# A change to a kernel

A Trainium2 kernel in raw Bass. Each change is traced through the code before it is run; then its result is given, and at the end why.

## The inputs

From the reference program:

~~~python
D_MODEL = 1024
BATCH = 1
SEQ = 1024
DEPTH = 2
GRID_W = 64
CTX_LEN = 256
F32 = jnp.float32
ALPHA = (2.0 * DEPTH) ** 0.25
BETA = (8.0 * DEPTH) ** -0.25
LN_EPS = 1e-5
NORM_EPS = 1e-6
NEG = -1e30
GLA_HEADS = 4
GLA_DK = 64
GLA_DV = 128
GLA_RANK = 16
GLA_TAU = 16.0
GLA_CHUNK = 64
NA_HEADS = 8
NA_DH = 64
NA_KH = 8
NA_KW = 16
ML_HEADS = 4
ML_DQK = 64
ML_DV = 128
ML_CHUNK = 64
SW_HEADS = 8
SW_KV_HEADS = 2
SW_DH = 64
SW_WINDOW = 128
SW_BLOCK = 128
ROPE_BASE = 10000.0
GLA_W = GLA_HEADS * GLA_DV
NA_W = NA_HEADS * NA_DH
ML_W = ML_HEADS * ML_DV
SW_W = SW_HEADS * SW_DH
EVEN_SPLITS = (GLA_HEADS * GLA_DK, GLA_HEADS * GLA_DK, GLA_W, GLA_W, 2 * GLA_RANK, NA_W, NA_W, NA_W, NA_W)
ODD_SPLITS = (ML_HEADS * ML_DQK, ML_HEADS * ML_DQK, ML_W, ML_W, 4 * ML_HEADS, SW_W, SW_KV_HEADS * SW_DH, SW_KV_HEADS * SW_DH, SW_W)
EVEN_IN = sum(EVEN_SPLITS)
ODD_IN = sum(ODD_SPLITS)
EVEN_OUT = GLA_W + NA_W
ODD_OUT = ML_W + SW_W
N_EVEN = (DEPTH + 1) // 2
N_ODD = DEPTH // 2
def setup_inputs(seed: int = 0) -> dict:
    key = jax.random.key(seed)
    ks = jax.random.split(key, 20)
    def nrm(k, shape, scale):
        return jax.random.normal(k, shape, F32) * scale
    ml_base = jnp.stack([jnp.full((ML_HEADS,), -1.0, F32), jnp.linspace(3.0, 6.0, ML_HEADS, dtype=F32)])
    return {
        'x': nrm(ks[0], (BATCH, SEQ, D_MODEL), 1.0),
        'c': nrm(ks[1], (BATCH, D_MODEL), 1.0),
        'ctx': nrm(ks[2], (BATCH, CTX_LEN, D_MODEL), 1.0),
        'c_ctx': nrm(ks[3], (D_MODEL,), 1.0),
        'w_ada': nrm(ks[4], (DEPTH, D_MODEL, 3 * D_MODEL), 0.5 * D_MODEL ** -0.5),
        'b_ada': nrm(ks[5], (DEPTH, 3 * D_MODEL), 0.02),
        'ln_g': 1.0 + nrm(ks[6], (DEPTH, D_MODEL), 0.02),
        'ln_b': nrm(ks[7], (DEPTH, D_MODEL), 0.02),
        'w_in_even': nrm(ks[8], (N_EVEN, D_MODEL, EVEN_IN), D_MODEL ** -0.5),
        'w_out_even': nrm(ks[9], (N_EVEN, EVEN_OUT, D_MODEL), BETA * EVEN_OUT ** -0.5),
        'gla_gate_w': nrm(ks[10], (N_EVEN, 2, GLA_RANK, GLA_HEADS * GLA_DK), GLA_RANK ** -0.5),
        'gla_gate_b': 2.0 + nrm(ks[11], (N_EVEN, 2, GLA_HEADS * GLA_DK), 0.1),
        'gla_norm_g': 1.0 + nrm(ks[12], (N_EVEN, GLA_W), 0.02),
        'na_rpb': nrm(ks[13], (N_EVEN, NA_HEADS, 2 * NA_KH - 1, 2 * NA_KW - 1), 0.1),
        'w_in_odd': nrm(ks[14], (N_ODD, D_MODEL, ODD_IN), D_MODEL ** -0.5),
        'w_out_odd': nrm(ks[15], (N_ODD, ODD_OUT, D_MODEL), BETA * ODD_OUT ** -0.5),
        'ml_gate_b': ml_base[None, None] + nrm(ks[16], (N_ODD, 2, 2, ML_HEADS), 0.1),
        'ml_norm_g': 1.0 + nrm(ks[17], (N_ODD, ML_W), 0.02),
        'sw_sink': nrm(ks[18], (N_ODD, SW_HEADS), 0.5),
    }
def setup_inputs(seed=0):
    import zlib
    import numpy as np
    out = dict(_drawn_inputs(seed))
    spreads = {}
    factors = {'ctx': 3.936,
     'c_ctx': 3.433,
     'b_ada': 6.716,
     'gla_gate_w': 4.282,
     'gla_gate_b': 8.0,
     'gla_norm_g': 38.57,
     'na_rpb': 64.0,
     'ml_norm_g': 60.042,
     'sw_sink': 64.0}
    for name, (base, spread) in spreads.items():
        noise = np.random.default_rng([zlib.crc32(name.encode()), seed]).standard_normal(out[name].shape)
        drawn = base * np.exp(spread * noise) if base else spread * noise
        out[name] = jnp.asarray(drawn.astype(out[name].dtype))
    for name, factor in factors.items():
        out[name] = (out[name] * factor).astype(out[name].dtype)
    return out
~~~

## The kernel

This version passes the check below. Parts that the changes do not touch are left out, as marked.

~~~python
from collections import namedtuple
from contextlib import ExitStack
import numpy as np
import concourse.bass as bass
from concourse import mybir
ALU = mybir.AluOpType
ACT = mybir.ActivationFunctionType
AX_X = mybir.AxisListType.X
F32 = mybir.dt.float32
P = 128
D = 1024
KT = D // P
LAT = 1024
CTX = 256
T = CTX + LAT
NT = T // P
CT = CTX // P
# ... lines 18 to 22 left out
CHUNK = 64
GRID_W = 64
ROWS = LAT // GRID_W
DH = 64
QSCALE = DH ** -0.5
NEG = -1e30
# ... lines 29 to 42 left out
BIAS = _off
VW = 129
VG = 8 * 3 + CT
GATE_ROWS = 64
WBUFS = 5
# ... lines 48 to 50 left out
FAST = (((0, 256), (512, 256)), ((CTX, 192), (CTX + 384, 192)))
NORMS = ([(0, 512), (512, 512), (LAST, 256)], [(0, 0), (CTX, 384), (CTX + 384, 384), (LAST, 256)])
# ... lines 53 to 59 stand in the diff
SEL_AT = 2 * LAT
GATES_AT = SEL_AT + 12 * P
GATES_SUM_AT = GATES_AT + 32 * KT
TABLES_W = GATES_SUM_AT + P
COLS = {}
# ... lines 65 to 91 left out
        lo, hi = max(t - 1, 2), min(t + 2, NT)
        nk, ctx_first = (hi - lo) * P, t == NT - 1
        bias = 0 if ctx_first else CTX + (lo - (t - 1)) * P
# ... lines 95 to 102 left out
GATE_ORDER = [0, 1, 2, 9, 3, 8, 4, 7, 5, 6]
# ... lines 104 to 107 left out
class Slot:
    pass
def interleave(main, filler):
    out, done, other = [], 0, 0
# ... lines 112 to 137 left out
    slots, passed, done, out = sum(not marked or s[0] == "gap" for s in main), 0, 0, []
# ... lines 139 to 166 left out
def paced(l, ci, head, centre, square, scale, following=0.8):
# ... lines 168 to 175 left out
        bank, stage = Slot(), Slot()
# ... lines 177 to 187 left out
def attention(l, fills, others):
# ... lines 189 to 208 left out
    out, at = [], 0
    for j in range(4):
        last = j == 3
        to = len(steps) if last else (j + 1) * per
        weave = interleave if l else alternate
        out += weave([s for step in steps[at:to] for s in step], fills[j])
        at = to
        if not last:
            to = (j + 1) * per + 3
# ... lines 218 to 220 left out
def scans(l, fills):
# ... lines 222 to 228 left out
    out, main = [], []
    for x in range(2 * NT + 3):
        if x in (NT, NT + 3):
            out += interleave(main, fills[x > NT])
# ... lines 233 to 238 stand in the diff
            main += [("lin_chunk", two, 0), ("lin_inside", two)]
        if one:
# ... lines 241 to 268 left out
        first, middle, second, third = (Slot() for _ in range(4))
# ... lines 270 to 299 left out
    out, at, used = [], 0, 0
    for n, e in enumerate(ends):
        out += products[at:e]
        at = e
# ... lines 304 to 307 left out
ROW_PARTS = ((0, CTX + 512), (CTX + 512, T))
# ... lines 309 to 345 left out
    last = attention(1, [rq[1], rq[2], rq[3], gates[7]], gates[4:7])
# ... lines 347 to 349 left out
        at = last.index(("top", ("att", 1, j, i), unit_of(("att", 1, j, i)), 1)) + 1
# ... lines 351 to 373 left out
        at = {"mm": 5, "rope": 5, "ada": 3, "ada_turn": 3, "lin_turn": 2, "rows_turn": 2, "vgather": 3, "gates": 3, "gates_sum": 3, "fast": 5}.get(st[0])
# ... lines 375 to 389 left out
BANK_OF, FORMER, BANK_TURN, BEFORE_ATT = {}, {}, {0: -1, 1: -2}, {}
# ... lines 391 to 399 left out
WEIGHT_AT = {k: n for n, k in enumerate(PLAN)}
# ... lines 401 to 420 left out
def before(uid, n=1):
# ... lines 422 to 433 left out
TURN_FORMER = turn_banks()
def turned_by(uid, hh):
    return max(g for g, group in enumerate(turn_groups(unit_of(uid))) for item in group if item and item[0] == hh)
class Counts:
    def __init__(self, known, sems):
        self.known, self.sems, self.now, self.new = known, sems, {}, {}
    def up(self, name, *keys, by=1):
        self.now[name] = self.now.get(name, 0) + by
        for key in keys:
# ... lines 443 to 445 left out
    def at(self, key):
        name, value = self.known[key] if self.known is not None else ("vector_done", 1)
        return self.sems[name], value
    def last(self, name):
        return self.sems[name], self.now[name]
# ... lines 451 to 454 left out
def build(nc, a, known):
    with ExitStack() as stack:
        def sb(name, shape):
            return stack.enter_context(nc.sbuf_tensor(name, shape, F32))
        def bank(name, n=1):
# ... lines 460 to 462 left out
        at, up = c.at, c.up
# ... lines 464 to 470 left out
        tables = sb("tables", [P, max(TABLES_W, 2 * BIAS)])
# ... lines 472 to 474 left out
        work = sb("work", [P, 4100 + 2 * T + P + 512])
        gate_w = sb("gate_w", [P, 512])
# ... lines 477 to 483 stand in the diff
        mixed = bank("mixed", 3)
        SCB = mixed[:, 512:1536]
        turned = bank("turned", 2)
        TP = [turned[:, 0:512], turned[:, 512:1024]]
        OV = mixed[:, 0:512]
        AV = TP[1][:, 0:P]
        MI = mixed[:, 512:1024]
        PJ = [bank("proj0"), mixed[:, 1024:1536], SC[:, 0:512], SC[:, 512:1024], MI, OV]
        def const(name):
            o, n = CONST[name]
            return consts[:, o:o + n]
# ... lines 495 to 497 left out
        ident = const("ident")
        def pq(slot):
            return pair[:, slot, 0:T]
        def pk(slot):
            return pair[:, slot, T:2 * T]
        def pv(slot):
            return pair[:, slot, 2 * T:2 * T + NT * 2 * VW].rearrange("p (t h w) -> p t h w", t=NT, h=2)
# ... lines 505 to 510 left out
        def lin_slot(l, p):
            return pair_slot(("ml" if l else "gla", p))[0]
# ... lines 513 to 555 left out
        def wait_bank(pe, u):
            former = FORMER[u]
            if former is None:
                return
            if isinstance(former, tuple):
                pe.wait_ge(*at(("softmax_dve", ("att", former[1], 3, N_UNITS[former[1]] - 1))))
            else:
# ... lines 563 to 575 stand in the diff
            o = t * 512 + d * 256 + p * P
# ... lines 577 to 584 stand in the diff
        def outs_of(l):
            vw = VW if l else P
            return SC[:, :].rearrange("p (h n) -> p h n", h=2)[:, :, 0:2 * vw].rearrange("p h (x w) -> p h x w", x=2)
        def both_tiles(ap, q):
# ... lines 589 to 596 stand in the diff
        osum = [work[:, 26 * P + 2 * VW:26 * P + 2 * VW + 512], work[:, 6788:7300]]
        x_stage = [work[:, o:o + 512] for o in (0, 512, 5120, 5632)]
# ... lines 599 to 601 left out
        def two(ap):
            return ap.rearrange("p (h n) -> p h n", h=2)
        def y_tiles(q):
            lo, hi = q["t"]
# ... lines 606 to 665 left out
        def step_before(q, first=0, by=1):
            n = q["p"] * (NT - first) + q["i"] - first - by
            return None if n < 0 else (q["l"], n // (NT - first), n % (NT - first) + first)
# ... lines 669 to 779 left out
        def _(pe):
            def done(ins, *keys):
                ins.then_inc(*up("tensor_done", *keys))
# ... lines 783 to 927 left out
                done(nc.tensor.matmul(PJ[BANK_OF[u]][:, 0:n], const("perm"), vstage[:, stage % 2, 0:n], start=True,
                                      stop=True), ("proj", u))
# ... lines 930 to 970 left out
            def s_ptrans(uid, unit, g):
                former = TURN_FORMER[(uid, g)]
                if former:
                    pe.wait_ge(*at(("pt", *former)))
# ... lines 975 to 1004 left out
            def s_gate0(t):
                if t == 0:
                    pe.wait_ge(*at(("filled_lr",)))
                    pe.wait_ge(*at(("loaded", "consts")))
                    for w in ("q", "k"):
                        pe.wait_ge(*at(("filled", "gla", 0, w)))
                x = GATE_ORDER.index(t)
                if x >= 2:
                    pe.wait_ge(*at(("g", GATE_ORDER[x - 2])))
                done(nc.tensor.matmul(SC[:, x % 2 * 512:x % 2 * 512 + 512], kvT[0:97, t * P:(t + 1) * P], gate_w[0:97, :],
                                      start=True, stop=True), ("gate", t))
            def s_lin_scale(q):
                l, p, i = q["l"], q["p"], q["i"]
# ... lines 1018 to 1077 stand in the diff
                done(last, ("attend", l, p, i))
            def s_lin_inside(q):
# ... lines 1080 to 1082 left out
                pe.wait_ge(*at(("attend_done", l, p, i)))
                pe.wait_ge(*at(("lin_o", l, p, i, 0)))
                for h in range(2):
                    for x, t in enumerate(q["t"]):
                        o = (2 * h + x) * CHUNK
# ... lines 1088 to 1105 stand in the diff
                if q["wanted"]:
                    if n:
                        pe.wait_ge(*at(("inside", l, p, i)))
                    elif step_before(q, first_wanted(l)):
                        pe.wait_ge(*at(("lin_read", *step_before(q, first_wanted(l)))))
                    for x, d in enumerate(q["d"]):
                        half = n if d == 0 else 1 - n
                        o = x * P + half * CHUNK
                        for h in range(2):
                            r = slice(h * DH, (h + 1) * DH)
# ... lines 1116 to 1122 stand in the diff
                    half = n if d == 0 else 1 - n
                    r = slice(half * CHUNK, (half + 1) * CHUNK)
                    for h in range(2):
                        o = x * P + h * DH
                        last = nc.tensor.matmul(TP[half][h * DH:(h + 1) * DH, P:P + vw], buf(q, "kd")[r, o:o + DH],
                                                pv(slot)[r, t, h, 0:vw], start=True, stop=True)
                done(last, ("update", l, p, i, n))
            def s_lin_turn(q, u):
# ... lines 1131 to 1137 left out
            def s_rows_turn(t, u):
# ... lines 1139 to 1142 left out
                for n, (x, k) in enumerate((x, k) for x in (t, t + 1) for k in (0, 6, 7)):
                    last = nc.tensor.transpose(PJ[BANK_OF[u]][:, n * GATE_ROWS:(n + 1) * GATE_ROWS],
                                               yT[0:GATE_ROWS, k, x * P:(x + 1) * P],
                                               ident[0:GATE_ROWS, 0:GATE_ROWS])
                done(last, ("proj", u))
# ... lines 1148 to 1154 stand in the diff
                if s[0] in part:
                    part[s[0]](*s[1:])
        @block.vector
        def _(dve):
            V = nc.vector
            def link(ins, *keys):
                ins.then_inc(*up("vector_done", *keys))
                dve.wait_ge(*c.last("vector_done"))
# ... lines 1163 to 1332 left out
            def s_top(uid, unit, hh):
# ... lines 1334 to 1337 left out
                if before(uid, 3):
                    dve.wait_ge(*at(("turned", before(uid, 3), turned_by(before(uid, 3), hh))))
                if l == 0 and i == 0:
                    dve.wait_ge(*at(("bias", j, hh)))
# ... lines 1342 to 1353 left out
            def s_ptrans(uid, unit, g):
                _, l, j, i = uid
                if g % 2:
                    dve.wait_ge(*at(("turned", uid, g)))
                    if before(uid, 2):
                        dve.wait_ge(*at(("pv", before(uid, 2))))
                    n = len(turn_groups(unit)[g]) * P
                    link(V.tensor_copy(prob_t[i % 2][:, 512 * g:512 * g + n], TP[1][:, 0:n]), ("pt", uid, g))
            def s_pv(uid, unit):
                _, l, j, i = uid
                dve.wait_ge(*at(("pv", uid)))
# ... lines 1365 to 1372 left out
            def s_gate0(t):
# ... lines 1374 to 1379 left out
                    link(V.memset(state[d], 0.0), *([("state0", l, p)] if d else []))
            def s_lin_scale(q):
# ... lines 1382 to 1398 stand in the diff
                if l == 0:
                    link(V.tensor_tensor(tiles(kd), ks, tiles(ekd), ALU.mult))
# ... lines 1401 to 1409 left out
                link(V.tensor_tensor(two(buf(q, "qin")), both_tiles(pq(slot), q), two(decays(q)), ALU.mult),
                     ("scale_done", l, p, i))
            def s_lin_attend(q):
                if not q["wanted"]:
                    return
                l, p, i = q["l"], q["p"], q["i"]
# ... lines 1416 to 1429 stand in the diff
                    o = x * P + half * CHUNK + (CHUNK - 1 if d == 0 else 0)
                    link(V.scalar_tensor_tensor(out=state[d][:, 0:vw], in0=state[d][:, 0:vw],
                                                scalar=decays(q)[:, o:o + 1], in1=TP[half][:, P:P + vw],
                                                op0=ALU.mult, op1=ALU.add), ("state", l, p, i, n, d))
            def s_lin_out(q):
# ... lines 1435 to 1441 stand in the diff
                if q["second"] and sum_before(q):
# ... lines 1443 to 1470 left out
            def s_lin_norm(q):
                l, p, i = q["l"], q["p"], q["i"]
                dve.wait_ge(*at(("rms", l, p, i)))
                scale = rstat[:, 4:8].unsqueeze(2).broadcast_to([P, 4, P])
                link(V.tensor_tensor(tiles(osum[i % 2]), tiles(osum[i % 2]), scale, ALU.mult), ("lin_y", l, p, i))
            def s_rows(part):
                lo, hi = ROW_PARTS[part]
                dve.wait_ge(*at(("gates_filled", hi)))
                for ci in norms_of(lo, hi - lo):
                    dve.wait_ge(*at(("spill", ci)))
                if part == 0:
                    dve.wait_ge(*at(("att_pe", 0, 3)))
# ... lines 1483 to 1499 stand in the diff
                                          R[3][f, lo - 1:lo] if part else 0.0, ALU.add, ALU.max))
                first, then = slice(CTX - 1, None, -1), slice(T - 1, CTX - 1, -1)
                if part == 0:
# ... lines 1503 to 1522 stand in the diff
                if f == 0:
# ... lines 1524 to 1547 left out
            def s_blend():
                scale, shift = mods[:, 1, 8:16, :], mods[:, 1, 0:8, :]
# ... lines 1550 to 1553 left out
            def s_next(ci, f):
# ... lines 1555 to 1557 left out
                link(V.tensor_scalar(y, y, col("ln_g", f), col("ln_b", f), ALU.mult, ALU.add), ("x_after", 0, ci, f))
# ... lines 1559 to 1565 stand in the diff
                if s[0] in part:
                    part[s[0]](*s[1:])
        @block.scalar
        def _(act):
            def link(ins, *keys):
                ins.then_inc(*up("scalar_done", *keys))
                act.wait_ge(*c.last("scalar_done"))
            def run(out, in_, func, keys=(), **kw):
                link(nc.scalar.activation(out, in_, func, **kw), *keys)
# ... lines 1575 to 1602 left out
            def s_mm(kind, dest, t0, n, u, stage, part):
# ... lines 1604 to 1647 left out
                elif dest == "kk":
                    act.wait_ge(*at(("lin_pe", False, 1)))
# ... lines 1650 to 1683 left out
            def s_ptrans(uid, unit, g):
                if g % 2:
                    return
                act.wait_ge(*at(("turned", uid, g)))
# ... lines 1688 to 1691 left out
            def s_gate0(t):
                act.wait_ge(*at(("gate", t)))
                x = GATE_ORDER.index(t)
                if x >= 2:
                    act.wait_ge(*at(("g", GATE_ORDER[x - 2])))
# ... lines 1697 to 1700 left out
            def s_lin_scale(q):
                l, p, i = q["l"], q["p"], q["i"]
                act.wait_ge(*at(("scale", l, p, i)))
                former = step_before(q, 0, 3)
# ... lines 1705 to 1730 stand in the diff
                l, p, i = q["l"], q["p"], q["i"]
                act.wait_ge(*at(("proj", u)))
                for h in range(2):
                    f = 2 * p + h
                    keys = []
                    if h:
                        keys = [("proj_free", u)]
# ... lines 1738 to 1740 left out
            def s_rows(part):
                lo, hi = ROW_PARTS[part]
# ... lines 1743 to 1771 left out
            def s_scale(l, ci, f):
                t0, n = NORMS[l][ci]
                act.wait_ge(*at(("scaled", l, ci, f)))
                if l == 0:
                    parts = [(1, 0, CTX), (0, CTX, n)] if t0 == 0 else [(0, t0, t0 + n)]
                    for w, lo, hi in parts:
                        run(hT[:, f, lo:hi], yT[:, f, lo:hi], ACT.Identity,
                            ([("h1_made", ci, f)] + ([("h1", ci)] if f == KT - 1 else [])) if w == 0 else [],
                            scale=blend[:, 0, f, w:w + 1], bias=blend[:, 1, f, w:w + 1])
                    return
# ... lines 1782 to 1788 stand in the diff
                if s[0] in part:
                    part[s[0]](*s[1:])
        @block.gpsimd
        def _(pool):
            def s_ptrans(uid, unit, g):
                if uid[1] and g == len(turn_groups(unit)) - 1:
# ... lines 1795 to 1800 left out
                    pool.tensor_tensor(sums, sums, unit_tokens(yT[:, 4 + j, :], unit), ALU.mult).then_inc(
                        *up("pool_done", ("sums_gated", uid)))
            def s_recip(uid, unit):
                pool.wait_ge(*at(("recip", uid)))
                if before(uid, 2):
                    two_back = before(uid, 2)
                    pool.wait_ge(*at(("turned", two_back, len(turn_groups(unit_of(two_back))) - 1)))
# ... lines 1808 to 1815 left out
def constants():
# ... lines 1817 to 1819 left out
    near, far = s % CHUNK <= t[:, 0:CHUNK], s % CHUNK >= t[:, 0:CHUNK]
    parts = {
        "ident": np.eye(P), "ones": np.ones((P, P)),
# ... lines 1823 to 1829 stand in the diff
    perm = np.zeros((P, P))
# ... lines 1831 to 1851 left out
        where = (pos // GRID_W if r % DH < DH // 2 else pos % GRID_W).astype(np.float32)
# ... lines 1853 to 1870 left out
        for to, fr in starts:
# ... lines 1872 to 1900 left out
    return np.stack([columns(k).reshape(KT, P, P).transpose(1, 0, 2) for k in PLAN + FIRST]), np.ascontiguousarray(lr)
# ... lines 1902 to 1912 left out
        lo = o + (CTX if r else 0)
# ... lines 1914 to 1959 left out
~~~

## The check

Each version is built for the chip and then run in the instruction-level simulator with its race detector on. The run must end, and the outputs must be finite and agree with the reference within bounds. A version can fail by a data race, a semaphore race, a deadlock, NaN or inf, wrong values, a read of memory that it has not written, or a refusal by the build. The simulator fills memory that was never written with NaN and refuses most reads of bytes that still belong to an earlier tile.

## Change 1, to the kernel above

~~~diff
--- before.py
+++ after.py
@@ -53,7 +53,7 @@
 CONST = {}
 _off = 0
 for _name, _w in (("ident", P), ("tri_f", P), ("tri_b", P), ("stri_f", P), ("stri_b", P), ("ones", P),
-                  ("mask", 3 * CHUNK), ("add", 3 * CHUNK), ("perm", P), ("band", 3 * P + 2 * CTX)):
+                  ("mask", 3 * CHUNK), ("add", 3 * P), ("perm", P), ("band", 3 * P + 2 * CTX)):
     CONST[_name] = (_off, _w)
     _off += _w
 CONST_W = _off
@@ -233,6 +233,14 @@
             main = []
         now, one, two, three = (steps[x - y] if 0 <= x - y < 2 * NT else None for y in range(4))
         turned = three and three["second"] and three["wanted"]
+        if l:
+            main += [("lin_norm", three)] * bool(turned) + ([("ml_update", two), ("ml_past", two)] if two else [])
+            main += [("ml_scale", now)] * bool(now) + [("ml_attend", one)] * bool(one)
+            main += [("ml_keys", now), ("ml_mask", now)] if now else []
+            main += [("ml_inside", two)] * bool(two) + [("lin_turn", three, Slot())] * bool(turned)
+            main += [("lin_out", two)] * bool(two) + [("lin_square", two)] * bool(two and two["second"] and two["wanted"])
+            main += [("lin_mul", now)] * bool(now) + [("gap",)]
+            continue
         if turned:
             main.append(("lin_square", three))
         if two:
@@ -477,7 +485,7 @@
         tokc = sb("tokc", [P, NT, 3, 8])
         rows2 = work[0:GATE_ROWS, 4100:4100 + 2 * T].rearrange("p (a b) -> p a b", a=2)
         blend = sb("blend", [P, 2, KT, 2])
-        rowm = sb("rowm", [GATE_ROWS, T // CHUNK])
+        rowm = sb("rowm", [GATE_ROWS, NT])
         stat = sb("stat", [P, 4, 8])
         rstat = sb("rstat", [P, 16])
         SC = bank("scores", 2)
@@ -563,13 +571,17 @@
                 pe.wait_ge(*at(("proj_free", former)))
         def lin(at, n=2):
             return work[:, at * P:(at + n) * P]
-        enb, ekd, kin, squares = lin(6), lin(8), lin(10), lin(24, 1)
+        enb, ekd, kin = lin(6), lin(8), lin(10)
+        def squares(l):
+            return work[:, 6660:6788] if l else lin(24, 1)
         def decays(q):
             return lin(2 * ((q["p"] * NT + q["i"]) % 3))
-        def weigh(q):
-            return lin(6 + 2 * (q["i"] % 2))
+        weigh = lin(6, 4)
         def buf(q, name):
-            return lin({"kd": 12, "qin": 16, "at": 20}[name] + 2 * (q["i"] % 2))
+            odd = q["i"] % 2
+            if q["l"]:
+                return lin(18 + 4 * odd, 4) if name == "at" else lin({"kd": 10, "qin": 14}[name] + 2 * odd)
+            return lin({"kd": 12, "qin": 16, "at": 20}[name] + 2 * odd)
         gates_of = yT[:, 4:8, :].rearrange("p k t -> p (k t)")
         gate_temp = [work[:, 4100:4612], work[:, 4612:5124]]
         def log_gates(t, d, p):
@@ -577,8 +589,10 @@
             return gates_of[:, o:o + P]
         def of_two(c):
             return mixed[:, 0:1024].rearrange("p (b n) -> p b n", b=2)[:, :, c * P:(c + 1) * P]
+        def attended():
+            return mixed[:, 0:1024].rearrange("p (b n) -> p b n", b=2)[:, :, 2 * P:4 * P]
         def keys_turned(l):
-            return of_two(3) if l else tiles(OV[:, 0:2 * P])
+            return tiles((MI if l else OV)[:, 0:2 * P])
         def out_of(l, h, x):
             vw = VW if l else P
             return SC[:, h * 512 + x * vw:h * 512 + (x + 1) * vw]
@@ -589,8 +603,9 @@
             lo, hi = q["t"]
             return ap.rearrange("p (t n) -> p t n", n=P)[:, lo:hi + 1:hi - lo, :]
         def by_heads(q, name):
-            o = CHUNK * q["d"][0]
-            return const(name)[:, o:o + 2 * CHUNK].unsqueeze(1).broadcast_to([P, 2, 2 * CHUNK])
+            w = P if q["l"] else CHUNK
+            o = w * q["d"][0]
+            return const(name)[:, o:o + 2 * w].unsqueeze(1).broadcast_to([P, 2, 2 * w])
         def tiles(ap):
             return ap.rearrange("p (x n) -> p x n", n=P)
         state = [work[:, 26 * P + d * VW:26 * P + (d + 1) * VW] for d in range(2)]
@@ -1018,60 +1033,116 @@
                 if i == 0:
                     for w in ("q", "k", "v0"):
                         pe.wait_ge(*at(("filled", "ml" if l else "gla", p, w)))
-                    if l:
-                        pe.wait_ge(*at(("rows_turned", NT - 2)))
-                        pe.wait_ge(*at(("tables",)))
-                if l == 0 and p == 0:
+                if p == 0:
                     for t in q["t"]:
                         pe.wait_ge(*at(("g", t)))
                 if step_before(q):
                     pe.wait_ge(*at(("scale_act", *step_before(q))))
                     pe.wait_ge(*at(("scale_done", *step_before(q))))
-                former = step_before(q)
-                if former and (not l or former[2] >= CT):
-                    pe.wait_ge(*at(("attend_done", *former)))
-                def turn_keys(x, to):
-                    t = q["t"][x]
-                    return nc.tensor.transpose(to, pk(lin_slot(l, p))[:, t * P:(t + 1) * P], ident)
-                if l:
-                    if q["wanted"]:
-                        for h in range(2):
-                            for x, (d, t) in enumerate(zip(q["d"], q["t"])):
-                                o = SEL_AT + (4 + d * 4 + 2 * p + h) * P
-                                for half in range(2):
-                                    r = slice(half * CHUNK, (half + 1) * CHUNK)
-                                    nc.tensor.matmul(OV[r, (2 * h + x) * CHUNK:(2 * h + x + 1) * CHUNK],
-                                                     tables[0:GATE_ROWS, o:o + CHUNK],
-                                                     rows2[:, 0, t * P + half * CHUNK:t * P + (half + 1) * CHUNK],
-                                                     start=True, stop=True)
-                    done(turn_keys(0, OV[:, 384:512]), ("spread", p, i))
-                    for x, (d, t) in enumerate(zip(q["d"], q["t"])):
-                        o = SEL_AT + (2 * d + p) * P
-                        nc.tensor.matmul(MI[:, x * P:(x + 1) * P], tables[0:GATE_ROWS, o:o + P],
-                                         rows2[:, 1, t * P:(t + 1) * P], start=True, stop=True)
-                    done(turn_keys(1, MI[:, 384:512]), ("scale", l, p, i))
-                    return
+                    pe.wait_ge(*at(("attend_done", *step_before(q))))
                 for x, (d, t) in enumerate(zip(q["d"], q["t"])):
                     g = log_gates(t, d, p)
                     nc.tensor.matmul(MI[:, x * P:(x + 1) * P], g, const("tri_" + "fb"[d]), start=True, stop=True)
                     nc.tensor.matmul((OV, MI)[x][:, 384:512], const("stri_" + "fb"[d]), g, start=True, stop=True)
-                for x in range(2):
-                    last = turn_keys(x, OV[:, x * P:(x + 1) * P])
+                for x, t in enumerate(q["t"]):
+                    last = nc.tensor.transpose(OV[:, x * P:(x + 1) * P], pk(lin_slot(l, p))[:, t * P:(t + 1) * P], ident)
                 done(last, ("scale", l, p, i))
+            def s_ml_scale(q):
+                p, i = q["p"], q["i"]
+                if i == 0:
+                    for w in ("q", "k", "v0"):
+                        pe.wait_ge(*at(("filled", "ml", p, w)))
+                    pe.wait_ge(*at(("rows_turned", NT - 2)))
+                    pe.wait_ge(*at(("tables",)))
+                if step_before(q):
+                    pe.wait_ge(*at(("scale_act", *step_before(q))))
+                    pe.wait_ge(*at(("scale_done", *step_before(q))))
+                two_back = step_before(q, 0, 2)
+                if two_back and two_back[2] >= CT:
+                    pe.wait_ge(*at(("attend_done", *two_back)))
+                if q["wanted"]:
+                    for h in range(2):
+                        for x, (d, t) in enumerate(zip(q["d"], q["t"])):
+                            o = SEL_AT + (4 + d * 4 + 2 * p + h) * P
+                            last = nc.tensor.matmul(TP[0][:, (2 * h + x) * P:(2 * h + x + 1) * P], tables[0:GATE_ROWS, o:o + P],
+                                                    rows2[:, 0, t * P:(t + 1) * P], start=True, stop=True)
+                    done(last, ("spread", p, i))
+                for x, (d, t) in enumerate(zip(q["d"], q["t"])):
+                    o = SEL_AT + (2 * d + p) * P
+                    nc.tensor.matmul(OV[:, x * P:(x + 1) * P], tables[0:GATE_ROWS, o:o + P],
+                                     rows2[:, 1, t * P:(t + 1) * P], start=True, stop=True)
+            def s_ml_keys(q):
+                p, i = q["p"], q["i"]
+                for x, t in enumerate(q["t"]):
+                    last = nc.tensor.transpose(keys_turned(1)[:, x, :], pk(lin_slot(1, p))[:, t * P:(t + 1) * P], ident)
+                done(last, ("scale", 1, p, i))
+            def s_ml_past(q):
+                p, i = q["p"], q["i"]
+                if not q["wanted"]:
+                    return
+                pe.wait_ge(*at(("scale_done", 1, p, i)))
+                for d in range(2):
+                    pe.wait_ge(*at(("state", 1, p, i - 1, 1, d)))
+                if step_before(q, CT):
+                    pe.wait_ge(*at(("lin_read", *step_before(q, CT))))
+                for x, d in enumerate(q["d"]):
+                    for h in range(2):
+                        r = slice(h * DH, (h + 1) * DH)
+                        last = nc.tensor.matmul(out_of(1, h, x), buf(q, "qin")[r, x * P:(x + 1) * P], state[d][r, 0:VW],
+                                                start=True, stop=False, skip_group_check=True)
+                done(last, ("lin_o", 1, p, i, 1))
+            def s_ml_attend(q):
+                p, i = q["p"], q["i"]
+                if not q["wanted"]:
+                    return
+                pe.wait_ge(*at(("scale_act", 1, p, i)))
+                if step_before(q, CT):
+                    pe.wait_ge(*at(("attend_done", *step_before(q, CT))))
+                for x, t in enumerate(q["t"]):
+                    for h in range(2):
+                        r = slice(h * DH, (h + 1) * DH)
+                        keys, queries = (ap(lin_slot(1, p))[r, t * P:(t + 1) * P] for ap in (pk, pq))
+                        last = nc.tensor.matmul((OV, MI)[h][:, 2 * P + x * P:2 * P + (x + 1) * P], keys, queries,
+                                                start=True, stop=True)
+                done(last, ("attend", 1, p, i))
+            def s_ml_update(q):
+                p, i = q["p"], q["i"]
+                if i == NT - 1:
+                    return
+                pe.wait_ge(*at(("scale_done", 1, p, i)))
+                if i == 0:
+                    pe.wait_ge(*at(("state0", 1, p)))
+                for d in range(2) if i else ():
+                    pe.wait_ge(*at(("state", 1, p, i - 1, 1, d)))
+                for x, t in enumerate(q["t"]):
+                    for h in range(2):
+                        o = x * P + h * DH
+                        last = nc.tensor.matmul(TP[1][h * DH:(h + 1) * DH, x * VW:(x + 1) * VW], buf(q, "kd")[:, o:o + DH],
+                                                pv(lin_slot(1, p))[:, t, h, 0:VW], start=True, stop=True)
+                done(last, ("update", 1, p, i, 1))
+            def s_ml_inside(q):
+                p, i = q["p"], q["i"]
+                if not q["wanted"]:
+                    return
+                pe.wait_ge(*at(("attend_done", 1, p, i)))
+                pe.wait_ge(*at(("lin_o", 1, p, i, 1)))
+                for h in range(2):
+                    for x, t in enumerate(q["t"]):
+                        o = (2 * h + x) * P
+                        last = nc.tensor.matmul(out_of(1, h, x), buf(q, "at")[:, o:o + P], pv(lin_slot(1, p))[:, t, h, 0:VW],
+                                                start=False, stop=True, skip_group_check=True)
+                done(last, ("inside", 1, p, i), *([("lin_pe", True, p)] if i == NT - 1 else []))
             def s_lin_attend(q):
                 if not q["wanted"]:
                     return
                 l, p, i = q["l"], q["p"], q["i"]
                 pe.wait_ge(*at(("scale_done", l, p, i)))
-                for x, t in enumerate(q["t"]):
+                for x in range(2):
                     for half in range(2):
-                        a, b = x * P + half * CHUNK, t * P + half * CHUNK
+                        a = x * P + half * CHUNK
                         for h in range(2):
                             r = slice(h * DH, (h + 1) * DH)
-                            if l:
-                                keys, queries = (ap(lin_slot(l, p))[r, b:b + CHUNK] for ap in (pk, pq))
-                            else:
-                                keys, queries = (ap[r, a:a + CHUNK] for ap in (kin, buf(q, "qin")))
+                            keys, queries = (ap[r, a:a + CHUNK] for ap in (kin, buf(q, "qin")))
                             last = nc.tensor.matmul((OV, MI)[h][half * CHUNK:(half + 1) * CHUNK,
                                                                     256 + x * CHUNK:256 + (x + 1) * CHUNK],
                                                     keys, queries, start=True, stop=True)
@@ -1088,18 +1159,17 @@
                         for half in range(2):
                             r = slice(half * CHUNK, (half + 1) * CHUNK)
                             last = nc.tensor.matmul(out_of(l, h, x)[r, :], buf(q, "at")[r, o:o + CHUNK],
-                                                    pv(lin_slot(l, p))[r, t, h, 0:VW if l else P], start=False,
+                                                    pv(lin_slot(l, p))[r, t, h, 0:P], start=False,
                                                     stop=False, skip_group_check=True)
                 done(last, ("inside", l, p, i))
             def s_lin_chunk(q, n):
                 l, p, i = q["l"], q["p"], q["i"]
-                slot, vw = lin_slot(l, p), (VW if l else P)
+                slot, vw = lin_slot(l, p), P
                 if n == 0:
                     pe.wait_ge(*at(("scale_done", l, p, i)))
                 if n == 0 and i == 0:
                     pe.wait_ge(*at(("state0", l, p)))
-                    if l == 0:
-                        pe.wait_ge(*at(("g", GATE_ORDER[-1])))
+                    pe.wait_ge(*at(("g", GATE_ORDER[-1])))
                 else:
                     for d in range(2):
                         pe.wait_ge(*at(("state", l, p, *((i, 0) if n else (i - 1, 1)), d)))
@@ -1116,7 +1186,7 @@
                             last = nc.tensor.matmul(out_of(l, h, x)[half * CHUNK:(half + 1) * CHUNK, :],
                                                     buf(q, "qin")[r, o:o + CHUNK], state[d][r, 0:vw], start=(n == 0),
                                                     stop=(n == 1), skip_group_check=True)
-                    done(last, ("lin_o", l, p, i, n), *([("lin_pe", bool(l), p)] if i == NT - 1 and n else []))
+                    done(last, ("lin_o", l, p, i, n), *([("lin_pe", False, p)] if i == NT - 1 and n else []))
                 if i == NT - 1 and n == 1:
                     return
                 for x, (d, t) in enumerate(zip(q["d"], q["t"])):
@@ -1148,7 +1218,8 @@
             part = {"setup": s_setup, "ada": s_ada, "ada_turn": s_ada_turn, "early": s_early,
                     "mm": s_mm, "fast": s_fast, "gates": s_gates, "gates_sum": s_gates_sum, "rope": s_rope, "vgather": s_vgather, "scores": s_scores,
                     "ptrans": s_ptrans, "pv": s_pv, "gate0": s_gate0,
-                    "lin_scale": s_lin_scale, "lin_attend": s_lin_attend,
+                    "lin_scale": s_lin_scale, "lin_attend": s_lin_attend, "ml_scale": s_ml_scale, "ml_keys": s_ml_keys,
+                    "ml_past": s_ml_past, "ml_attend": s_ml_attend, "ml_update": s_ml_update, "ml_inside": s_ml_inside,
                     "lin_inside": s_lin_inside, "lin_chunk": s_lin_chunk, "lin_turn": s_lin_turn, "rows_turn": s_rows_turn,
                     "column_sum": s_column_sum, "centre": s_centre, "square_sum": s_square_sum}
             for s in SCHEDULE:
@@ -1382,17 +1453,41 @@
                 l, p, i = q["l"], q["p"], q["i"]
                 if i == 0 and p == 0:
                     clear_state(l, p)
-                if l and q["wanted"]:
-                    dve.wait_ge(*at(("spread", p, i)))
-                    link(V.tensor_tensor(two(weigh(q)), two(OV[:, 0:2 * P]), by_heads(q, "add"), ALU.add),
-                         ("masked", p, i))
+            def s_ml_mask(q):
+                if q["wanted"]:
+                    dve.wait_ge(*at(("spread", q["p"], q["i"])))
+                    link(V.tensor_tensor(two(weigh), two(TP[0]), by_heads(q, "add"), ALU.add), ("masked", q["p"], q["i"]))
+            def s_ml_attend(q):
+                p, i = q["p"], q["i"]
+                if not q["wanted"]:
+                    return
+                dve.wait_ge(*at(("weighed", p, i)))
+                dve.wait_ge(*at(("attend", 1, p, i)))
+                if (p, i) != (1, NT - 1):
+                    dve.wait_ge(*at(("scale", *step_before(q, 0, -1))))
+                if step_before(q, CT, 2):
+                    dve.wait_ge(*at(("inside", *step_before(q, CT, 2))))
+                link(V.tensor_tensor(two(buf(q, "at")), attended(), two(weigh), ALU.mult), ("attend_done", 1, p, i))
+            def s_ml_update(q):
+                p, i = q["p"], q["i"]
+                if i == NT - 1:
+                    return
+                dve.wait_ge(*at(("update", 1, p, i, 1)))
+                if q["wanted"]:
+                    dve.wait_ge(*at(("lin_o", 1, p, i, 1)))
+                for x, d in enumerate(q["d"]):
+                    o = x * P + (P - 1 if d == 0 else 0)
+                    link(V.scalar_tensor_tensor(out=state[d][:, 0:VW], in0=state[d][:, 0:VW], scalar=decays(q)[:, o:o + 1],
+                                                in1=TP[1][:, x * VW:(x + 1) * VW], op0=ALU.mult, op1=ALU.add),
+                         ("state", 1, p, i, 1, d))
             def s_lin_mul(q):
                 l, p, i = q["l"], q["p"], q["i"]
                 slot = lin_slot(l, p)
                 dve.wait_ge(*at(("scale_act", l, p, i)))
                 former = step_before(q, 0, 2)
                 if former:
-                    dve.wait_ge(*at(("update", *former, 0 if former[2] == NT - 1 else 1)))
+                    if l == 0 or former[2] < NT - 1:
+                        dve.wait_ge(*at(("update", *former, 0 if former[2] == NT - 1 else 1)))
                     if former[2] == NT - 1:
                         dve.wait_ge(*at(("lin_o", *former, 1)))
                 kd, ks = buf(q, "kd"), keys_turned(l)
@@ -1416,14 +1511,13 @@
                 dve.wait_ge(*at(("attend", l, p, i)))
                 if step_before(q, first_wanted(l), 2):
                     dve.wait_ge(*at(("inside", *step_before(q, first_wanted(l), 2))))
-                other = two(weigh(q)) if l else by_heads(q, "mask")
-                link(V.tensor_tensor(two(buf(q, "at")), of_two(2), other, ALU.mult),
+                link(V.tensor_tensor(two(buf(q, "at")), of_two(2), by_heads(q, "mask"), ALU.mult),
                      ("attend_done", l, p, i))
             def s_lin_chunk(q, n):
                 l, p, i = q["l"], q["p"], q["i"]
                 if i == NT - 1 and n == 1:
                     return
-                vw = VW if l else P
+                vw = P
                 dve.wait_ge(*at(("update", l, p, i, n)))
                 for x, d in enumerate(q["d"]):
                     half = n if d == 0 else 1 - n
@@ -1435,7 +1529,7 @@
                 l, p, i = q["l"], q["p"], q["i"]
                 if not q["wanted"]:
                     return
-                dve.wait_ge(*at(("lin_o", l, p, i, 1)))
+                dve.wait_ge(*at(("inside", l, p, i) if l else ("lin_o", l, p, i, 1)))
                 keys = [("lin_read", l, p, i)] + ([("lin_dve", bool(l), p)] if i == NT - 1 else [])
                 if i == NT - 1 and p == 0:
                     clear_state(l, 1)
@@ -1483,17 +1577,17 @@
                     for slot in range(2):
                         link(V.memset(pv(slot)[:, :, :, P:VW], 1.0), ("v_ones", slot))
                 R = [yT[0:GATE_ROWS, k, :] for k in range(KT)]
-                C = [x.rearrange("p (c n) -> p c n", n=CHUNK) for x in R]
+                C = [x.rearrange("p (c n) -> p c n", n=P) for x in R]
                 link(V.scalar_tensor_tensor(out=R[2][:, lo:hi], in0=R[1][:, lo:hi], scalar=-1.0, in1=R[1][:, lo:hi],
                                             op0=ALU.mult, op1=ALU.min), ("rows_abs", part))
                 dve.wait_ge(*at(("rows_log", part)))
                 link(V.scalar_tensor_tensor(out=R[1][:, lo:hi], in0=R[1][:, lo:hi], scalar=0.0, in1=R[2][:, lo:hi],
                                             op0=ALU.min, op1=ALU.subtract))
                 f, b = slice(0, 32), slice(32, 64)
-                chunks, back = slice(lo // CHUNK, hi // CHUNK), slice(hi - 1, lo - 1 if lo else None, -1)
+                chunks, back = slice(lo // P, hi // P), slice(hi - 1, lo - 1 if lo else None, -1)
                 link(V.memset(R[4][:, lo:hi], 1.0))
                 link(V.memset(C[4][f, chunks, 0], 0.0))
-                link(V.memset(C[4][b, chunks, CHUNK - 1], 0.0))
+                link(V.memset(C[4][b, chunks, P - 1], 0.0))
                 link(V.tensor_tensor_scan(R[2][f, lo:hi], R[4][f, lo:hi], R[1][f, lo:hi], 0.0, ALU.mult, ALU.add))
                 link(V.tensor_tensor_scan(R[2][b, back], R[4][b, back], R[1][b, back], 0.0, ALU.mult, ALU.add))
                 link(V.tensor_tensor_scan(R[3][f, lo:hi], R[1][f, lo:hi], R[0][f, lo:hi],
@@ -1503,20 +1597,20 @@
                     link(V.tensor_tensor_scan(R[3][b, first], R[1][b, first], R[0][b, first], 0.0, ALU.add, ALU.max))
                     return
                 link(V.tensor_tensor_scan(R[3][b, then], R[1][b, then], R[0][b, then], R[3][b, 0:1], ALU.add, ALU.max))
-                n = T // CHUNK
+                n = NT
                 link(V.memset(rowm[:, :], 0.0))
-                link(V.tensor_copy(rowm[f, 1:n], C[3][f, 0:n - 1, CHUNK - 1]))
+                link(V.tensor_copy(rowm[f, 1:n], C[3][f, 0:n - 1, P - 1]))
                 link(V.tensor_copy(rowm[b, 0:n - 1], C[3][b, 1:n, 0]))
-                link(V.memset(rowm[b, CTX // CHUNK - 1:CTX // CHUNK], 0.0))
+                link(V.memset(rowm[b, CTX // P - 1:CTX // P], 0.0))
                 link(V.tensor_copy(rowm[b, n - 1:n], R[3][b, 0:1]))
                 link(V.tensor_tensor(R[0], R[0], R[2], ALU.subtract))
                 u = rows2[:, 0, :]
-                uc = u.rearrange("p (c n) -> p c n", n=CHUNK)
+                uc = u.rearrange("p (c n) -> p c n", n=P)
                 link(V.tensor_tensor(u, R[2], R[3], ALU.subtract))
-                m = rowm[:, :].unsqueeze(2).broadcast_to([GATE_ROWS, n, CHUNK])
-                link(V.tensor_tensor(rows2[:, 1, :].rearrange("p (c n) -> p c n", n=CHUNK), uc, m, ALU.add))
-                for r, e in ((f, CHUNK - 1), (b, 0)):
-                    ul = uc[r, :, e:e + 1].broadcast_to([32, n, CHUNK])
+                m = rowm[:, :].unsqueeze(2).broadcast_to([GATE_ROWS, n, P])
+                link(V.tensor_tensor(rows2[:, 1, :].rearrange("p (c n) -> p c n", n=P), uc, m, ALU.add))
+                for r, e in ((f, P - 1), (b, 0)):
+                    ul = uc[r, :, e:e + 1].broadcast_to([32, n, P])
                     link(V.tensor_tensor(C[6][r, :, :], C[0][r, :, :], ul, ALU.add), *([("rows_dve",)] if e == 0 else []))
             def s_centre(l, ci, f):
                 t0, n = NORMS[l][ci]
@@ -1559,7 +1653,8 @@
             part = {"setup": s_setup, "ada": s_ada, "ada_turn": s_ada_turn,
                     "modulate": s_modulate, "mm": s_mm, "fast": s_fast, "wsum": s_wsum, "tsum": s_tsum,
                     "rope": s_rope, "vgather": s_vgather, "top": s_top, "recip": s_recip, "ptrans": s_ptrans, "pv": s_pv,
-                    "gate0": s_gate0, "lin_scale": s_lin_scale, "lin_mul": s_lin_mul,
+                    "gate0": s_gate0, "lin_scale": s_lin_scale, "lin_mul": s_lin_mul, "ml_scale": s_lin_scale,
+                    "ml_mask": s_ml_mask, "ml_attend": s_ml_attend, "ml_update": s_ml_update,
                     "lin_attend": s_lin_attend, "lin_chunk": s_lin_chunk, "lin_out": s_lin_out, "lin_norm": s_lin_norm, "rows": s_rows,
                     "centre": s_centre, "square_sum": s_square_sum, "scale": s_scale, "blend": s_blend, "next": s_next}
             for s in SCHEDULE:
@@ -1705,26 +1800,38 @@
                 if former:
                     for d in range(2):
                         act.wait_ge(*at(("state", *former, 0 if former[2] == NT - 1 else 1, d)))
-                if l == 0:
-                    if step_before(q):
-                        act.wait_ge(*at(("scale_done", *step_before(q))))
-                    run(tiles(ekd), of_two(3), ACT.Exp)
-                    run(decays(q), MI[:, 0:256], ACT.Exp)
-                    run(enb, MI[:, 0:256], ACT.Exp, [("scale_act", l, p, i)], scale=-1.0)
-                    return
-                run(decays(q), MI[:, 0:256], ACT.Copy, [] if q["wanted"] else [("scale_act", l, p, i)])
-                if q["wanted"]:
-                    act.wait_ge(*at(("masked", p, i)))
-                    for x, (d, t) in enumerate(zip(q["d"], q["t"])):
-                        for h in range(2):
-                            o, hc = (2 * h + x) * CHUNK, d * 4 + 2 * p + h
-                            w = weigh(q)[:, o:o + CHUNK]
-                            run(w, w, ACT.Exp, [("scale_act", l, p, i)] if x and h else [], bias=tokc[:, t, 0, hc:hc + 1])
+                if step_before(q):
+                    act.wait_ge(*at(("scale_done", *step_before(q))))
+                run(tiles(ekd), of_two(3), ACT.Exp)
+                run(decays(q), MI[:, 0:256], ACT.Exp)
+                run(enb, MI[:, 0:256], ACT.Exp, [("scale_act", l, p, i)], scale=-1.0)
+            def s_ml_mask(q):
+                p, i = q["p"], q["i"]
+                if not q["wanted"]:
+                    return
+                act.wait_ge(*at(("masked", p, i)))
+                for x, (d, t) in enumerate(zip(q["d"], q["t"])):
+                    for h in range(2):
+                        hc = d * 4 + 2 * p + h
+                        w = weigh[:, (2 * h + x) * P:(2 * h + x + 1) * P]
+                        run(w, w, ACT.Exp, [("weighed", p, i)] if x and h else [], bias=tokc[:, t, 0, hc:hc + 1])
+            def s_ml_keys(q):
+                p, i = q["p"], q["i"]
+                act.wait_ge(*at(("scale", 1, p, i)))
+                one = step_before(q)
+                if one and one[2] >= CT:
+                    act.wait_ge(*at(("attend_done", *one)))
+                former = step_before(q, 0, 3)
+                if former:
+                    for key in ([("scale_done", *former)] if former[2] == NT - 1 else
+                                [("state", *former, 1, d) for d in range(2)]):
+                        act.wait_ge(*at(key))
+                run(decays(q), OV[:, 0:256], ACT.Copy, [("scale_act", 1, p, i)])
             def s_lin_square(q):
                 l, p, i = q["l"], q["p"], q["i"]
                 act.wait_ge(*at(("lin_sum" if l else "lin_read", l, p, i)))
                 for x in range(4):
-                    run(squares, osum[i % 2][:, x * P:(x + 1) * P], ACT.Square, accum_out=rstat[:, x:x + 1])
+                    run(squares(l), osum[i % 2][:, x * P:(x + 1) * P], ACT.Square, accum_out=rstat[:, x:x + 1])
                 run(rstat[:, 0:4], rstat[:, 0:4], ACT.Ln, scale=1.0 / P, bias=col("eps", 1))
                 run(rstat[:, 4:8], rstat[:, 0:4], ACT.Exp, [("rms", l, p, i)], scale=-0.5)
             def s_lin_turn(q, u):
@@ -1782,7 +1889,7 @@
                 run(yT[:, f, t0:t0 + n], hT[:, f, t0:t0 + n], ACT.Identity, [("x_after", l, ci, f)],
                     bias=col("ln_b", l * 8 + f))
             part = {"setup": s_setup, "early_copy": s_early_copy, "mm": s_mm, "fast": s_fast, "gates": s_gates, "gates_sum": s_gates_sum, "exp": s_exp, "ptrans": s_ptrans,
-                    "gate0": s_gate0, "lin_scale": s_lin_scale, "lin_square": s_lin_square, "lin_turn": s_lin_turn,
+                    "gate0": s_gate0, "lin_scale": s_lin_scale, "ml_mask": s_ml_mask, "ml_keys": s_ml_keys, "lin_square": s_lin_square, "lin_turn": s_lin_turn,
                     "rows": s_rows, "rows_exp": s_rows_exp, "rows_turn": s_rows_turn,
                     "centre": s_centre, "rstd": s_rstd, "scale": s_scale}
             for s in SCHEDULE:
@@ -1823,7 +1930,7 @@
         "tri_f": same * (s <= t) / GLA_TAU, "tri_b": same * (s >= t) / GLA_TAU,
         "stri_f": same * (s > t) / GLA_TAU, "stri_b": same * (s < t) / GLA_TAU,
         "mask": np.concatenate([near, far, near], 1) * 1.0,
-        "add": np.where(np.concatenate([near, far, near], 1), 0.0, NEG),
+        "add": np.where(np.concatenate([s <= t, s >= t, s <= t], 1), 0.0, NEG),
         "band": np.concatenate([np.zeros((P, CTX)), np.where(t >= s, 0.0, NEG), np.zeros((P, P)),
                                 np.where(t <= s, 0.0, NEG), np.zeros((P, CTX))], 1),
     }
~~~

### Trace

1. The diff in order.
   - Constant `add` widens from 192 to 384 columns.
   - `scans` gets a layer-1 step order with the new `ml_*` steps.
   - `rowm` becomes [64, 10].
   - In `work`: `weigh` becomes one buffer at 768:1280. For layer 1, `kd` sits at blocks 10/12, `qin` at 14/16, `at` at 18/22 (4 wide), and `squares` at 6660:6788.
   - `attended`, `keys_turned` and `by_heads` select 128-wide views.
   - PE: `s_lin_scale` becomes layer 0 only; `s_ml_scale`, `s_ml_keys`, `s_ml_past`, `s_ml_attend`, `s_ml_update` and `s_ml_inside` are new, on OV, MI, TP[0], TP[1] and SC.
   - DVE: `s_ml_mask`, `s_ml_attend`, `s_ml_update`; altered waits in `s_lin_mul` and `s_lin_out`; rows per 128 tokens.
   - ACT: `s_ml_mask`, `s_ml_keys`. Host: a 128-wide causal `add`.

2. Space and layout. `add` grows 768 bytes per partition and `rowm` shrinks by 40. Many allocations are left out, so no total can be formed. In `work`, blocks 0-5 are decays, 6-9 weigh, 10-13 kd, 14-17 qin, 18-25 at, then state from 3328 to 3586, `osum[0]` to 4098, `rows2` 4100:6660, squares 6660:6788, `osum[1]` 6788:7300. Any other user of 6660:6788 is in omitted lines.

3. Rows. Parts are (0,768) and (768,1280), giving tiles 0:6 and 6:10; `rowm` has ten entries. `rowm[f, 1:n]` takes the last column of tiles 0..8, `rowm[b, 0:n-1]` the first column of tiles 1..9, entry CTX//P-1 = 1 is zeroed, and entry 9 takes `R[3][b, 0:1]`. This matches the forward order and the backward order of context, then latents. The mask `s <= t` has keys on partitions and queries on columns, as `s_ml_attend` produces them. Shapes agree: `two(TP[0])` and `by_heads` are both [128, 2, 256].

4. Does the new order deadlock? In trip x, PE runs update(x-2), past(x-2), scale(x), attend(x-1), keys(x), inside(x-2), turn(x-3). DVE runs norm(x-3), update(x-2), attend(x-1), mask(x), out(x-2), mul(x). ACT runs keys(x), mask(x), turn(x-3), square(x-2).
   - DVE attend(x-1) waits for `scale` of step x, which PE signals in keys(x); that step has no wait, and PE attend(x-1) needs only `scale_act` of x-1 and an older `attend_done`.
   - ACT keys(x) waits for `attend_done` of x-1, which needs `weighed` of x-1 from the previous trip.
   - PE inside(x-2) needs the previous trip's `attend_done`.
   First trips: at x=2, update(0,0) needs `state0`, set by DVE at x=0. At the pair boundary, update(1,0) at x=12 needs `state0` of pair 1, cleared in `lin_out(0,9)` at x=11. At the end, (1,9) skips the forward `scale` wait. No cycle.

5. Could a bank be shared at once?
   - OV: scale(x) waits for `scale_act` of x-1 and `attend_done` of x-2, so the ACT copy and the DVE read are over.
   - MI: keys(x) is written before DVE attend(x-1) reads, through its wait on `scale`; attend(x) on PE follows `scale_done` of x, taken in scale(x+1).
   - TP[0]: the spread of x+1 follows `scale_done` of x, which comes after DVE mask(x).
   - TP[1]: the next update waits for `state` of the previous step.
   - SC: past waits for `lin_read`.
   The printed lines close all five.

6. SBUF reuse. `qin` slot i%2 is rewritten by mul(x) while past(x-2) might read it: `update` is signalled before past on PE, so that wait alone would not suffice. DVE's own update(x-2) has already waited on `lin_o` when wanted, and for step 9 `s_lin_mul` waits on `lin_o` itself. Decays rotate over three buffers; ACT waits for both `state` keys of three steps back, or `scale_done` for step 9, which has no state update. `weigh` is consumed by DVE attend(x-1) before mask(x) on the same engine, each `link` waiting for completion. `at` waits on `inside` two wanted steps back. No race appears.

7. Keys for (i=2): past waits for `state` of i=1, n=1, which update(1) writes. `lin_o` is signalled only with n=1, and the printed layer-1 waits use n=1. `update` exists for i ≤ 8, and `s_lin_mul` skips i=9. Consistent.

8. State arithmetic. The update multiplies `state` by the decay at column 127 (forward) or 0 (backward) of the tile and adds `TP[1][:, x * VW:...]`, columns 0:129 and 129:258 of one bank. DVE waits on `lin_o` before altering the state that past reads. Correct.

9. Does the SC accumulation survive its start flags? `out_of(1, h, x)` is `SC[:, h * 512 + x * 129 ...]`, so h picks the bank and both x lie in the same bank: 0:129 and 129:258. `s_ml_past` loops x outside and h inside, each matmul writing all 128 partitions with `start=True, stop=False`. In bank 0:
   - (x=0, h=0) clears the bits, overwrites 0:129 and sets those bits.
   - (x=1, h=0) with `start=True` again clears the bits of the whole 2 KiB bank on all four quadrants, then sets only 129:258.
   The Trainium skill's page "PSUM — Partial Sum Buffer" says a first matmul clears the entire bank on the quadrants written, and an open group's next non-first matmul then overwrites instead of adding, without an error. Bank 1 does the same for h=1.

10. Then `s_ml_inside` writes with `start=False`. For x=0 the bits are clear, so the within-tile product replaces `qin · state`; for x=1 it adds. Every wanted step of both pairs loses the past term, numerator and denominator column alike, for the tile at x=0.

11. Might the simulator clear only the addressed elements? In the old `s_lin_chunk` at n=0, x=0 writes one 64-row half and x=1 the other, since `half = n if d == 0 else 1 - n`. The remaining half of each x is first written by `lin_inside` with `start=False`, which is right only because the other x's start cleared the bank there. The passing code therefore relies on bank-wide clearing per quadrant, and its two starts fall in disjoint quadrants. The new step puts both starts in the same quadrants, so that protection is gone. `skip_group_check=True` leaves no group check to raise.

12. Size of the error: at i=2 the state already holds two context tiles, and by i=9 nine tiles. Dropping that for one direction changes both the sum and its normaliser, and the layer output passes on through a strongly scaled norm. Values stay finite: column 128 still holds the within-tile sum.

13. Weighing: orders and banks close on printed lines, and the space total stays unseen. The fault in step 9 is certain on every schedule, since PE matmuls complete in program order. The forecast is finite but wrong output.

Verdict before the run: it gives wrong values (chance of passing: 5 in 100).

### Result

The version failed with a data race.

~~~text
PsumBankConflict: PSUM bank conflict (core 0): PE WRITE(mixed) and the earlier DVE READ(mixed) both use PSUM bank 3, partitions 0-31, and nothing orders them: the earlier instruction is DVE instruction #1109 and engine PE is only synchronized with DVE instructions through #1106.
Prior Instruction I-11693 : DVE TensorTensor wait:S[vector_done]>=1028 out=[dt.float32@work_set+1664:[[7300, 128], [1, 128]]] in=[dt.float32@mixed_set+640:[[1536, 128], [1, 128]], dt.float32@tokc_set+226:[[240, 128], [1, 2], [0, 64]]] op=AluOpType.mult  update:S[vector_done]++1
Current Instruction I-6574 :  PE Matmult out=[dt.float32@mixed_set+768:[[1536, 128], [1, 128]]] in=[dt.float32@pair_set+759808:[[11776, 64], [1, 128]], dt.float32@pair_set+761088:[[11776, 64], [1, 128]]] start_tensor_calc=True stop_tensor_calc=True tile_size=(64, 128) tile_position=(64, 0) 
~~~

## Trying a fix

DVE #1109 multiplies `mixed` 640:768, which is `keys_turned(1)[:, 1, :]`, into work 1664, the odd `kd` slot. The `tokc` offset 226 = 9·24 + 8 + 2 names tile 9, d = 0, p = 1, so this is `s_lin_mul` of step (1,9). PE writes `mixed` 768:896, `MI` for h = 1, x = 0 in `s_ml_attend`. Elsewhere `s_ml_scale` of the next step takes `scale_done` first. For (1,9) no next step exists, and `scale_act` does not order this DVE read. PE knows DVE through #1106. Step 5 of the trace missed this tail. The consumer itself must wait for its own `scale_done`, which covers the last step too. The start flags named in step 9 also need mending: only x = 0 may clear each bank.

~~~diff
--- before.py
+++ after.py
@@ -1090,5 +1090,5 @@
                         r = slice(h * DH, (h + 1) * DH)
                         last = nc.tensor.matmul(out_of(1, h, x), buf(q, "qin")[r, x * P:(x + 1) * P], state[d][r, 0:VW],
-                                                start=True, stop=False, skip_group_check=True)
+                                                start=(x == 0), stop=False, skip_group_check=True)
                 done(last, ("lin_o", 1, p, i, 1))
             def s_ml_attend(q):
@@ -1097,4 +1097,5 @@
                     return
                 pe.wait_ge(*at(("scale_act", 1, p, i)))
+                pe.wait_ge(*at(("scale_done", 1, p, i)))
                 if step_before(q, CT):
                     pe.wait_ge(*at(("attend_done", *step_before(q, CT))))
~~~

`scale_done` follows both key reads in DVE order, and `s_lin_mul` of (1,9) runs one trip before PE's attend, so the wait closes no cycle. In each SC bank x = 0 clears the bits, x = 1 overwrites its clear columns, and `s_ml_inside` adds to both. No count or allocation changes. What remains is a further fault hidden behind the race: omitted row code or the handover to attention at the end of the scans. The printed lines show none. Chance of passing: 83 in 100.

The patched version passed the check.

The run confirms that the race is gone and no check fails; the patched version was not run on a chip. The patch cures the race at its source and gives up no overlap in earlier trips, where `s_ml_scale` already took `scale_done`. The kept `scale_act` wait is redundant, since `s_lin_mul` takes that key before `scale_done`. The layer-1 key products of `s_lin_mul` stand in left-out lines between its printed key read and its printed `scale_done`; that DVE #1109 is one of them is read from the offsets in the message. The hunk `start=(x == 0)` was never tested alone, so the run does not prove it necessary.

## Why change 1 failed

Accesses by two engines to one PSUM bank and partition group must be ordered. The Trainium skill's PSUM page agrees: bank by quadrant counts, even at disjoint columns. Such an overlap raises PSUM_COLLISION and can corrupt the read, so a chip would be harmed when the two coincide. In the kernel before the change, `s_lin_attend` itself waited for `scale_done` of its own step.

The trace in hindsight. Step 5 went wrong at `MI`: "attend(x) on PE follows `scale_done` of x, taken in scale(x+1)". It assumed that a scale(x+1) always exists. `main += [("ml_scale", now)] * bool(now)` drops it at trip 20, where `one` is (1, 9). Step 4 ran the end only for DVE's forward `scale` wait. Listing PE's waits for that trip would have shown nothing that orders its write into `MI` after `s_lin_mul` of the same step. Step 5's "The printed lines close all five" and step 13's claim that orders and banks close are therefore false.

The second fault, described in steps 9 and 10, follows from the clearing rule that step 9 cites. The patched version does not have it, since `start=(x == 0)` lets x=1 overwrite cleared bits and leaves x=0's bits set. Its wrong values were never seen in a run: the race was reported first. Ranking it first overlooked that values are judged on outputs, after the run.

To carry over. When a software-pipelined loop moves a wait out of the step that needs it into the next step's code, run the last trip, where that next step is absent. Check there which wait still orders each pair of engines sharing a PSUM bank and quadrant.
